# A change to a kernel

A Trainium2 kernel in Tile. Each change is traced through the code before it is run; then its result is given, and at the end why.

## The inputs

From the reference program:

~~~python
D_MODEL = 1024
BATCH = 1
SEQ = 512
DEPTH = 1
HEAD_DIM = 64
ROPE_DIM = HEAD_DIM // 4
ROPE_THETA = 500000.0
NORM_EPS = 1e-6
ATTN_SCALE = HEAD_DIM ** -0.5
NSA_HEADS = 8
NSA_GROUPS = 2
NSA_REP = NSA_HEADS // NSA_GROUPS
CMP_LEN = 32
CMP_STRIDE = 16
CMP_HIDDEN = 256
SEL_BLOCK = 64
SEL_TOPN = 8
WINDOW = 512
WIN_QBLOCK = 128
NSA_QCHUNK = 64
MOBA_HEADS = 8
MOBA_BLOCK = 256
MOBA_TOPK = 3
MOBA_QCHUNK = 16
PAD_MULT = 256
D_FF = ((-(-8 * D_MODEL // 3)) + 255) // 256 * 256
PLE_DIM = 256
IN_SPLITS = ((NSA_HEADS * HEAD_DIM,) + (NSA_GROUPS * HEAD_DIM,) * 6 + (3 * NSA_HEADS,)
             + (MOBA_HEADS * HEAD_DIM,) * 3 + (D_MODEL, D_MODEL))
IN_COLS = sum(IN_SPLITS)
IN_CUTS = tuple(int(c) for c in np.cumsum(IN_SPLITS)[:-1])
kernel_name = 'hybrid_nsa_moba_swiglu_ple'
_drawn_inputs = setup_inputs
def setup_inputs(seed: int = 0) -> dict:
    key = jax.random.key(seed)
    ks = jax.random.split(key, 25)
    def normal(k, shape, scale):
        return jax.random.normal(k, shape, jnp.float32) * scale
    def gain(k, n):
        return 1.0 + 0.1 * jax.random.normal(k, (DEPTH, n), jnp.float32)
    L, dh = DEPTH, HEAD_DIM
    nsa_w, moba_w = NSA_HEADS * dh, MOBA_HEADS * dh
    return {
        'x': normal(ks[0], (BATCH, SEQ, D_MODEL), 1.0),
        'p': normal(ks[1], (DEPTH, BATCH, SEQ, PLE_DIM), 1.0),
        'positions': jnp.tile(jnp.arange(SEQ, dtype=jnp.int32)[None, :], (BATCH, 1)),
        'g_mix': gain(ks[2], D_MODEL),
        'w_in': normal(ks[3], (L, D_MODEL, IN_COLS), D_MODEL ** -0.5),
        'nsa_q_gain': gain(ks[4], dh),
        'nsa_kc_gain': gain(ks[5], dh),
        'nsa_ks_gain': gain(ks[6], dh),
        'nsa_kw_gain': gain(ks[7], dh),
        'nsa_pe_k': normal(ks[8], (L, CMP_LEN, dh), 0.1),
        'nsa_pe_v': normal(ks[9], (L, CMP_LEN, dh), 0.1),
        'nsa_ck_w1': normal(ks[10], (L, CMP_LEN * dh, CMP_HIDDEN), (CMP_LEN * dh) ** -0.5),
        'nsa_ck_w2': normal(ks[11], (L, CMP_HIDDEN, dh), CMP_HIDDEN ** -0.5),
        'nsa_cv_w1': normal(ks[12], (L, CMP_LEN * dh, CMP_HIDDEN), (CMP_LEN * dh) ** -0.5),
        'nsa_cv_w2': normal(ks[13], (L, CMP_HIDDEN, dh), CMP_HIDDEN ** -0.5),
        'moba_q_gain': gain(ks[14], dh),
        'moba_k_gain': gain(ks[15], dh),
        'w_up_nsa': normal(ks[16], (L, nsa_w, D_MODEL), nsa_w ** -0.5),
        'w_up_moba': normal(ks[17], (L, moba_w, D_MODEL), moba_w ** -0.5),
        'w_out': normal(ks[18], (L, D_MODEL, D_MODEL), D_MODEL ** -0.5),
        'g_ffn': gain(ks[19], D_MODEL),
        'w_ffn_in': normal(ks[20], (L, D_MODEL, 2 * D_FF), D_MODEL ** -0.5),
        'w_ffn_out': normal(ks[21], (L, D_FF, D_MODEL), D_FF ** -0.5),
        'g_ple': gain(ks[22], D_MODEL),
        'w_ple_gate': normal(ks[23], (L, D_MODEL, D_MODEL), D_MODEL ** -0.5),
        'w_ple_proj': normal(ks[24], (L, PLE_DIM, D_MODEL), PLE_DIM ** -0.5),
    }
def setup_inputs(seed=0):
    import zlib
    import numpy as np
    out = dict(_drawn_inputs(seed))
    spreads = {}
    factors = {'nsa_q_gain': 7.878,
     'nsa_kc_gain': 8.0,
     'nsa_ks_gain': 8.0,
     'nsa_kw_gain': 8.0,
     'nsa_pe_k': 8.0,
     'nsa_pe_v': 4.021,
     'moba_q_gain': 7.311,
     'moba_k_gain': 7.804,
     'g_ple': 3.466}
    for name, (base, spread) in spreads.items():
        noise = np.random.default_rng([zlib.crc32(name.encode()), seed]).standard_normal(out[name].shape)
        drawn = base * np.exp(spread * noise) if base else spread * noise
        out[name] = __import__('jax').numpy.asarray(drawn.astype(out[name].dtype))
    for name, factor in factors.items():
        out[name] = (out[name] * factor).astype(out[name].dtype)
    return out
~~~

## The kernel

This version passes the check below. Parts that the changes do not touch are left out, as marked.

~~~python
from contextlib import ExitStack, nullcontext
import numpy as np
import concourse.bass as bass
import concourse.tile as tile
from concourse import mybir
from concourse._compat import with_exitstack
from concourse.masks import make_identity
F32 = mybir.dt.float32
F32R = mybir.dt.float32r
I32 = mybir.dt.int32
AF = mybir.ActivationFunctionType
OP = mybir.AluOpType
AX = mybir.AxisListType
PSUM = bass.MemoryType.PSUM
S = 512
D = 1024
KT = D // 128
QT = S // 128
DH = 64
# ... lines 20 to 26 stand in the diff
CH = 256
BIG = 1.0e30
WARM = 10
BIG_BUFS = 33
FILL_RATE = (0.95, 0.65, 80)
BEFORE_UM = 3
SCALE = "vvva"
INV_FREQ = [float.fromhex(v) for v in (
    "0x1.0000000000000p+0", "0x1.8d275e0000000p-3", "0x1.3411900000000p-5", "0x1.ddee9c0000000p-8",
    "0x1.72ba440000000p-10", "0x1.1f91f00000000p-12", "0x1.be21880000000p-15", "0x1.5a0f4e0000000p-17")]
def split_two_pi():
    from fractions import Fraction
    rest = Fraction(6283185307179586476925286766559, 10 ** 30)
    parts = []
    for _ in range(6):
        e = 0
        while rest * 2 ** e < 32:
            e += 1
        q = int(rest * 2 ** e)
        parts.append(float(Fraction(q, 2 ** e)))
        rest -= Fraction(q, 2 ** e)
    return parts
# ... lines 49 to 76 stand in the diff
            self.nc.vector.tensor_sub(l[:, a:b], t[:, a:b], h[:, a:b].bitcast(F32))
            yield
    def split(self, upto):
        while self.n_split < min(upto, len(self.units)):
            run(self.parts())
    def ahead(self):
        self.split(self.n_get + 2)
    def get(self, key):
        i = self.n_get
        assert self.units[i][0] == key, (self.units[i][0], key)
        self.n_get += 1
        self.split(i + self.depth)
        self.load(i + 6)
        return self.done.pop(i)
def run(gen):
    for _ in gen:
        pass
def weave(main, side, ratio=1.0, later=None, turn=0):
    acc, alive = 0.0, True
    for n, _ in enumerate(main):
        acc += ratio if later is None or n < turn else later
        while acc >= 1.0 and alive:
            acc -= 1.0
            try:
                next(side)
            except StopIteration:
                alive = False
        yield
    if alive:
        yield from side
def delay(gen, n):
    for _ in range(n):
        yield
    yield from gen
def chain(*gens):
    for g in gens:
        yield from g
def ordered(pattern, **gens):
    for c in pattern:
        if c != ".":
            next(gens[c], None)
        yield
    for g in gens.values():
        run(g)
def steps(gen, n):
    for _ in range(n):
        next(gen, None)
class Slabs:
    def __init__(self, make, name, dt=F32R):
        self.make, self.name, self.dt, self.tiles = make, name, dt, {}
    def tile(self, i):
        if i not in self.tiles:
            self.tiles[i] = self.make(f"{self.name}{i}", self.dt)
        return self.tiles[i]
    def __getitem__(self, k):
        return self.tile(k // 2)[:, k % 2, :]
@with_exitstack
def hybrid_kernel(ctx: ExitStack, tc: tile.TileContext, a, out):
    nc = tc.nc
    cp = ctx.enter_context(tc.tile_pool(name="cp", bufs=1))
    big = ctx.enter_context(tc.tile_pool(name="big", bufs=BIG_BUFS))
    wp = ctx.enter_context(tc.tile_pool(name="wp", bufs=3))
    pp = ctx.enter_context(tc.tile_pool(name="pp", bufs=3))
    sp = ctx.enter_context(tc.tile_pool(name="sp", bufs=5))
    ps = ctx.enter_context(tc.tile_pool(name="ps", bufs=1, space=PSUM))
# ... lines 142 to 147 stand in the diff
        return t.rearrange("p a b -> p (a b)")
    def slabs(name, dt=F32R):
        return Slabs(t4, name, dt)
    def t2(name, dt=F32):
        return sp.tile([128, 512], dt, name=name, tag="t2")
    def t5(name, dt=F32):
        return pp.tile([128, 1280], dt, name=name, tag="t5")
    def bank(name, tag, dt=F32):
        return ps.tile([128, 512], dt, name=name, tag=tag, bufs=2)
    def four(name, tags):
        return [bank(f"{name}{t}", tags[t // 2]) for t in range(QT)]
    def small(name, shape, dt=F32, bufs=2):
        return sp.tile(shape, dt, name=name, tag=name.rstrip("0123456789_"), bufs=bufs)
    def mixed(*names):
        for i in range(4):
            for nm in names:
                yield (nm, i), a[nm][i], {"cb": 512, "cc": 560}.get(nm, 1024)
    units = [*mixed("qm")]
    units += [(("kvc", i), a["kvc"][i], 1024) for i in range(2)]
    units += [*mixed("km", "k1"), *mixed("cb"), *mixed("v1", "qn"), *mixed("cc"), *mixed("vm")]
# ... lines 168 to 183 stand in the diff
    gv = cp.tile([128, 3, KT], F32, name="gv")
    A.dma_start(gv, a["gv"])
    pos_i = cp.tile([128, 5], I32, name="pos_i")
    A.dma_start(pos_i, a["pos"])
    xin = slabs("xin", F32)
    xh, xl = slabs("xh"), slabs("xl")
    def norm_split(src, gain, h, l):
        return (A.activation(h, src, AF.Copy, scale=gain).ins,
                V.scalar_tensor_tensor(l, src, gain, h.bitcast(F32), op0=OP.mult, op1=OP.subtract).ins)
    ssum = cp.tile([128, 512], F32, name="ssum")
    def add_square(src, first):
        if first:
            A.activation(ssum, src, AF.Square)
        else:
            q = t2("sqx")
            A.activation(q, src, AF.Square)
            G.tensor_tensor(ssum, ssum, q, op=OP.add)
    ones = cp.tile([128, 128], F32, name="ones")
    V.memset(ones, 1.0)
    wb = bank("warm", "v")
    for _ in range(WARM):
        T.matmul(wb[:, 0:128], ones, ones, start=True, stop=True)
    for kt in range(KT):
        nc.sync.dma_start(xin[kt], a["xT"][kt])
        if kt in (0, 3, 5):
            W.load(W.n_raw + 1)
    first = W.parts()
    next(first)
    for kt in range(KT):
        in_order = norm_split(xin[kt], gv[:, 0, kt:kt + 1], xh[kt], xl[kt])
        if kt == 0:
            with tc.issue_after(in_order[0]):
                next(first)
    xn = [t4(f"xn{tt}", F32) for tt in range(QT)]
    sq = cp.tile([128, QT], F32, name="sq")
    for tt in range(QT):
        nc.sync.dma_start(flat(xn[tt]), a["xN"][tt])
        A.activation(flat(xn[tt]), flat(xn[tt]), AF.Square, accum_out=sq[:, tt:tt + 1])
    hg = cp.tile([128, 6, 16], F32, name="hg")
    nc.sync.dma_start(hg, a["hg"].rearrange("(o h) d -> o h d", o=1).broadcast_to([128, 6, 16]))
    kg = cp.tile([128, 6], F32, name="kg")
    nc.sync.dma_start(kg[0:64], a["hgT"])
    pe = cp.tile([128, 2, 16], F32, name="pe")
    nc.sync.dma_start(pe, a["pe"])
    ident = cp.tile([128, 128], F32, name="ident")
    make_identity(nc, ident)
    identr = cp.tile([128, 128], F32R, name="identr")
    V.tensor_copy(identr, ident)
    pos_sum = cp.tile([64, 64], F32, name="pos_sum")
    V.tensor_copy(pos_sum, ident[0:64, 0:64])
    G.affine_select(pos_sum, pos_sum, pattern=[[0, 64]], base=-31, channel_multiplier=1,
                    compare_op=OP.not_equal, fill=1.0)
    half_neg = cp.tile([128, 32], F32, name="half_neg")
# ... lines 237 to 246 left out
        G.affine_select(t, t, pattern=[[128, t.shape[1]], [-16, NCMP]], base=-31, channel_multiplier=1,
                        compare_op=OP.is_ge, fill=f)
    cs2 = cp.tile([128, 5, 16], F32, name="cs2")
    sn2 = cp.tile([128, 5, 16], F32, name="sn2")
    def rope_tables():
# ... lines 252 to 267 left out
        ab = small("rb_", [128, 5, 8], bufs=1)
# ... lines 269 to 274 left out
    def rms_stats(name, tags="ss", sums=None):
        if sums is None:
            sums = bank(name + "b", tags[0])[:, :QT]
            for i in range(QT):
                T.matmul(sums[:, i:i + 1], ssum[:, i * 128:(i + 1) * 128], ones[:, 0:1], start=True, stop=True)
        ms = small("ms_", [128, QT])
        V.tensor_scalar(ms, sums, 1.0 / D, EPS, op0=OP.mult, op1=OP.add)
        rn = cp.tile([128, QT], F32, name=name + "rn")
        G.tensor_tensor(rn, ms, half_neg[:, :QT], op=OP.pow)
        rhn = cp.tile([128, QT], F32, name=name + "rh")
        V.tensor_scalar(rhn, rn, 0.5, None, op0=OP.mult)
        c = bank(name + "c", tags[1])
        dg = t2("dg")
        for i in range(QT):
            V.tensor_scalar(dg[:, i * 128:(i + 1) * 128], ident, rhn[:, i:i + 1], None, op0=OP.mult)
            T.matmul(c[:, i * 128:(i + 1) * 128], ones, dg[:, i * 128:(i + 1) * 128], start=True, stop=True)
        rb = cp.tile([128, 512], F32, name="rb", tag="rb", bufs=1)
        V.tensor_copy(rb, c)
        return rb, rn, rhn
    def natural(nm, n, banks):
        for u in range(4):
            wh, wl = W.get((nm, u))
            for tt in range(QT):
                sl = slice(tt * 128, (tt + 1) * 128)
                for j in range(2):
                    kt = 2 * u + j
                    h, l = xh[kt], xl[kt]
                    mh, ml = wh[:, j * n:(j + 1) * n], wl[:, j * n:(j + 1) * n]
# ... lines 303 to 308 left out
    def tmm(o, wh, wl, j, h, l, start, stop):
        sl = slice(j * 128, (j + 1) * 128)
        with tc.issue_after(anchors[-1]) if anchors else nullcontext():
            T.matmul(o, wh[:, sl], h, start=start, stop=False)
            T.matmul(o, wh[:, sl], l, start=False, stop=False)
            T.matmul(o, wl[:, sl], h, start=False, stop=stop)
    def ttile(key, o):
        wh, wl = W.get(key)
        for kt in range(KT):
            tmm(o, wh, wl, kt, xh[kt], xl[kt], kt == 0, kt == KT - 1)
            yield
    def head_norm(srcs, nh, np_, groups, rn=None, tt0=0, tables=None):
# ... lines 321 to 325 left out
        for g in groups:
# ... lines 327 to 330 left out
            ss, f = (small(nm, [128, 16])[p, :w] for nm in ("ss_", "hf_"))
# ... lines 332 to 362 left out
    tts = lambda tt: slice(tt * 128, (tt + 1) * 128)
    def split_turned(src, hl, gain):
        g = None if gain is None else gain[src[1]]
        x, hi, lo = src[0], hl[src[1]], hl[slice(64, 128) if src[1].start == 0 else slice(0, 64)]
# ... lines 367 to 402 left out
    nat = natural("qm", 512, qm_b)
# ... lines 404 to 410 left out
    G.affine_select(kgs, kgs, pattern=[[0, 6]], base=-16, channel_multiplier=1, compare_op=OP.is_ge, fill=1.0)
# ... lines 412 to 414 left out
    V.tensor_tensor(r20, rn0, rn0, op=OP.mult)
# ... lines 416 to 426 left out
    QM, KM, QN = slabs("QM"), slabs("KM"), slabs("QN")
# ... lines 428 to 448 left out
        V.scalar_tensor_tensor(kt_, o, 2.0, rb0, op0=OP.mult, op1=OP.mult)
# ... lines 450 to 472 left out
    def kv_chunk(banks, i, gi, tag):
        W.ahead()
        for tt in range(QT):
# ... lines 476 to 483 left out
        e, raw = (t2(nm).rearrange("p (k n) -> p k n", k=QT) for nm in ("kve", "kvr"))
        for tt in range(QT):
# ... lines 486 to 495 left out
    def hidden(nm, tag):
        o = bank(nm + "hid", tag)
        for u in range(4):
            wh, wl = W.get((nm + "1", u))
# ... lines 500 to 521 left out
    def cmp_kv(i, nm, tag):
# ... lines 523 to 526 left out
        th = t2("cth")[:, :128]
# ... lines 528 to 530 left out
        bv = th.rearrange("p (m c) -> p m c", m=2)
# ... lines 532 to 565 left out
    def cmp_scores():
        cd = t4("CD", F32)
        for half in range(2):
# ... lines 569 to 589 left out
            sv = s.rearrange("p (q h) -> p q h", q=2)
# ... lines 591 to 603 left out
    def beside(nat, ahead, after, side, wait):
        side = delay(side, wait)
# ... lines 606 to 621 left out
    side = ordered("fk.h.kh.c.hckh.c.c", f=finish(rest[1:]), h=heads(km_t, KM, "a", kg[:, 5:6]), c=cmp_kv(0, "k", "a"), k=kn)
# ... lines 623 to 626 left out
    side = ordered("ff", f=finish(rest))
# ... lines 628 to 631 left out
    side = ordered("khkhchch.c......kss.ss.ss.s.s", c=cmp_kv(1, "v", "a"), h=qn_h, k=kn, s=cmp_scores())
# ... lines 633 to 642 left out
    marks = []
    mark = cp.tile([128, 24], F32, name="mark")
    P_OFF = [0, 128, 384, 768]
    def attention(jobs):
# ... lines 647 to 649 left out
        def score(job, st, qts):
            b = bank("sb", "s")
            off = 0
            for qt in qts:
# ... lines 654 to 660 left out
                V.tensor_tensor_reduce(out=p, in0=o, in1=big_mask[:, 512 - n:512], op0=OP.add, op1=OP.min,
                                       scale=1.0, scalar=3.0e38, accum_out=st["m"][:, qt:qt + 1])
# ... lines 663 to 677 left out
        def turn(job, st, kbs):
            b = bank("pt", "b")
            off = 0
            for kb in kbs:
                st["off", kb] = off
                for qt in range(kb, QT):
                    last = T.transpose(b[:, off:off + 128],
# ... lines 685 to 696 left out
        def apply(job, st, kb):
# ... lines 698 to 700 left out
            cols = slice(st["off", kb], st["off", kb] + S - kb * 128)
# ... lines 702 to 711 left out
        for i in range(len(jobs) + 2):
# ... lines 713 to 736 left out
            if prev:
                turn(*prev, (1, 3))
                yield
                turn(*prev, (2,))
                apply(*prev, 0)
                yield
                apply(*prev, 1)
                apply(*prev, 3)
                yield
            old, prev = prev, cur
        anchors.clear()
    YM, YN = [slabs("YMh"), slabs("YMl")], [slabs("YNh"), slabs("YNl")]
    def k_of(src, name, j):
        return lambda: swap(src(), name, A), lambda: (src()[:, j, :], swaps[name][:, j, :])
    jobs = []
    for h in range(8):
        i, hh = divmod(h, 4)
        prep, k = k_of(lambda h=h: KM.tile(h // 2), f"M{h // 2}", h % 2)
        jobs.append(dict(h=h, first=True, last=True, q=QM[h], prep=prep, k=k, dst=YM, gate=None, cmp=None,
                         v=lambda kb, i=i, hh=hh: VM[i][kb // 2][:, kb % 2, hh]))
    for h in range(8):
        g = h // 4
        for kind in range(2):
            prep, k = k_of(lambda kind=kind: KN[kind], f"N{kind}", g)
            jobs.append(dict(h=h, first=kind == 0, last=kind == 1, q=QN[h], prep=prep, k=k, dst=YN,
                             gate=ginv[:, :, 3 * h + 1 + kind], cmp=(VC[:, h, :], g),
                             v=lambda kb, kind=kind, g=g: VN[kind][:, kb, g, :]))
    def up(nm, Y, done):
        for i in range(4):
            wh, wl = W.get((nm, i))
            os = []
            for j in range(2):
                o = bank(nm + "o", "a")
                os.append(o)
                for kt in range(4):
                    tmm(o, wh, wl, j * 4 + kt, Y[0][kt], Y[1][kt], kt == 0, kt == 3)
                    yield
                done(2 * i + j, o)
    def up_moba_done(o, b):
        t = GT[8 + o]
        V.scalar_tensor_tensor(t, t, 1.0, b, op0=OP.add, op1=OP.mult)
    VMt = [[t4(f"VM{i}{k}") for k in range(2)] for i in range(2)]
    VM = [[flat(VMt[i][k]).rearrange("p (k h d) -> p k h d", k=2, d=128) for k in range(2)] for i in range(2)]
    vm_b = four("vm", "sv")
    nat = natural("vm", 512, vm_b)
    att = attention(jobs)
    for n in range(16):
        next(nat)
        next(side, None)
        if n >= 12:
            tt = n - 12
# ... lines 788 to 809 stand in the diff
        V.scalar_tensor_tensor(ta, ta, 1.0, b, op0=OP.add, op1=OP.mult)
        G.tensor_tensor(ta, ta, tb, op=OP.add)
        A.activation(MH[o], ta, AF.Copy)
        V.tensor_sub(ML[o], ta, MH[o].bitcast(F32))
    for i in range(4):
        wh, wl = W.get(("un", i))
        os = [bank("uno", "ab"[j]) for j in range(2)]
        for kts in ((range(3), range(3, 4)) if i == 0 else (range(4),)):
            for j in range(2):
                for kt in kts:
# ... lines 820 to 851 stand in the diff
        j = len(ops[nm])
        h, l = (flat(t4(f"{nm}{x}{j}")) for x in "hl")
        c = cols(j)
# ... lines 855 to 976 stand in the diff
    def nat(w):
        n = w.shape[1]
        return f(w.reshape(4, 2, 128, n).transpose(0, 2, 1, 3).reshape(4, 128, 2 * n))
    def tra(w):
        k, m = w.shape
        return f(w.reshape(k // 128, 128, m // 128, 128).transpose(2, 1, 0, 3).reshape(m // 128, 128, k))
    def grp(t, n):
        m, p, k = t.shape
# ... lines 985 to 992 stand in the diff
    hg = np.concatenate([i[n] for n in ("nsa_q_gain", "nsa_kc_gain", "nsa_ks_gain", "nsa_kw_gain",
                                        "moba_q_gain", "moba_k_gain")], axis=0)
    def pet(p):
        return p[0].reshape(16, 2, DH).transpose(1, 2, 0).reshape(128, 16)
    return dict(
        xT=f(i["x"][0].T.reshape(KT, 128, S)),
        xN=f(i["x"][0].reshape(QT, 128, D)),
        pT=f(i["p"][0, 0].T.reshape(2, 128, S)),
        pos=f(pos5),
        gv=f(np.stack([i[n][0].reshape(KT, 128).T for n in ("g_mix", "g_ffn", "g_ple")], axis=1)),
        hg=f(hg[:, 0:16]),
        hgT=f(hg.T),
        pe=f(np.stack([pet(i["nsa_pe_k"]), pet(i["nsa_pe_v"])], axis=1)),
        qn=nat(w[:, 0:512]),
        kvc=tra(w[:, 512:768]),
        cb=nat(w[:, 768:1024]),
        cc=nat(w[:, 1024:1304]),
        qm=nat(w[:, 1304:1816]),
        km=nat(w[:, 1816:2328]),
        vm=nat(w[:, 2328:2840]),
        ga=tra(w[:, g0:g0 + 2048]),
        k1=f(i["nsa_ck_w1"][0].reshape(4, 4, 128, CH).transpose(0, 2, 1, 3).reshape(4, 128, 4 * CH)),
        v1=f(i["nsa_cv_w1"][0].reshape(4, 4, 128, CH).transpose(0, 2, 1, 3).reshape(4, 128, 4 * CH)),
# ... lines 1016 to 1026 stand in the diff
    from concourse.bass_utils import run_bass_kernel_spmd
    arrays = layout({k: np.asarray(v) for k, v in inputs.items()})
# ... lines 1029 to 1037 stand in the diff
~~~

## The check

Each version is built for the chip and then run in the instruction-level simulator with its race detector on. The run must end, and the outputs must be finite and agree with the reference within bounds. A version can fail by a data race, a semaphore race, a deadlock, NaN or inf, wrong values, a read of memory that it has not written, or a refusal by the build. The simulator fills memory that was never written with NaN and refuses most reads of bytes that still belong to an earlier tile. Tile gives a tile its slot at its first write; tiles of one tag take their slots in the order in which the code first writes them, while other ready work may be reordered; a deadlock over slots is found when the kernel is built.

## Change 1, to the kernel above

~~~diff
--- before.py
+++ after.py
@@ -20,7 +20,10 @@
 DFF = 2816
 NF = DFF // 128
 HF = NF // 2
-FQ = 4 * HF * 128
+FQ = HF * 512
+NP = NF // 2
+IQ = NP * 1024
+I_SUMS = [(i * 2048, min(IQ, (i + 1) * 2048)) for i in range(6)]
 F_ORDER = ("f11", "f12", "fs2", "fs1", "fs3", "fs4", "f22")
 EPS = 1e-6
 NCMP = 32
@@ -49,28 +52,43 @@
 class Weights:
     def __init__(self, nc, pool, units):
         self.nc, self.pool, self.units = nc, pool, units
-        self.raw, self.done = {}, {}
+        self.raw, self.done, self.kept = {}, {}, {}
         self.n_raw = self.n_split = self.n_get = 0
         self.depth = 2
     def load(self, upto):
         while self.n_raw < min(upto, len(self.units)):
             i = self.n_raw
-            src, n = self.units[i][1], self.units[i][2]
-            t = self.pool.tile([128, 1024], F32, name=f"wr{i}", tag="wr", bufs=3)
+            self.n_raw += 1
+            key, src, n, how = self.unit(i)
+            if src is None:
+                continue
+            make = self.other if how.get("keep") else self.raw_tile
+            t = make(f"wr{i}")
             for a, b in self.pieces(i, n):
                 self.nc.sync.dma_start(t[:, a:b], src[:, a:b])
             self.raw[i] = t
-            self.n_raw += 1
+    def unit(self, i):
+        u = self.units[i]
+        return u if len(u) == 4 else (*u, {})
+    def raw_tile(self, name):
+        return self.pool.tile([128, 1024], F32, name=name, tag="wr", bufs=3)
+    def half_tiles(self, i):
+        return [self.pool.tile([128, 1024], F32R, name=f"w{x}{i}", tag=f"w{x}", bufs=4) for x in "hl"]
     def pieces(self, i, n):
         return [(0, n // 2), (n // 2, n)] if i == 0 else [(0, n)]
     def parts(self):
         i = self.n_split
         self.load(i + 1)
         self.n_split += 1
-        n = self.units[i][2]
-        t = self.raw.pop(i)
-        h = self.pool.tile([128, 1024], F32R, name=f"wh{i}", tag="wh", bufs=4)
-        l = self.pool.tile([128, 1024], F32R, name=f"wl{i}", tag="wl", bufs=4)
+        key, src, n, how = self.unit(i)
+        if src is None:
+            t, more = (self.kept.pop(k) for k in how["sum"])
+            self.nc.vector.tensor_tensor(t[:, :n], t[:, :n], more[:, :n], op=OP.add)
+        else:
+            t = self.raw.pop(i)
+        if how.get("keep"):
+            self.kept[key] = t
+        h, l = how["tiles"](i) if "tiles" in how else self.half_tiles(i)
         self.done[i] = (h, l)
         for a, b in self.pieces(i, n):
             self.nc.scalar.activation(h[:, a:b], t[:, a:b], AF.Copy)
@@ -142,6 +160,8 @@
     dp = ctx.enter_context(tc.tile_pool(name="dp", bufs=1, space=bass.MemoryType.DRAM))
     V, A, G, T = nc.vector, nc.scalar, nc.gpsimd, nc.tensor
     fs = {nm: dp.tile([128, FQ], F32, name=nm) for nm in ("fs1", "fs2", "fs3", "fs4")}
+    gs = {nm: dp.tile([128, IQ], F32, name=nm) for nm in ("gs1", "gs3")}
+    ppd = [dp.tile([128, D], F32, name=f"ppd{i}") for i in range(QT)]
     def t4(name, dt=F32R):
         return big.tile([128, 2, 512], dt, name=name, tag="t4")
     def flat(t):
@@ -168,16 +188,26 @@
     units += [(("ga", i), a["ga"][i], 1024) for i in (*range(8, 16), *range(BEFORE_UM))]
     units += [(("um", i), a["um"][i], 1024) for i in range(4)]
     units += [(("ga", i), a["ga"][i], 1024) for i in range(BEFORE_UM, 8)]
-    for nm, c in (("un", 4), ("wo", 8), ("fi", 44)):
-        units += [((nm, i), a[nm][i], 1024) for i in range(c)]
+    units += [(("un", i), a["un"][i], 1024) for i in range(4)]
+    units += [((f"wo{n}", i), a[f"wo{n}"][i], 1024) for n in range(2) for i in range(3)]
+    units += [((f"wo{n}", 3), a[f"wo{n}"][3], 1024) for n in range(2)]
+    units += [(("pj", i), a["pj"][i], 1024) for i in range(2)]
+    for p in range(NP):
+        for nm, src in (("g11", a["g11"]), ("s1", gs["gs1"]), ("s2", ("s1", "g11")), ("g12", a["g12"]),
+                        ("s3", gs["gs3"]), ("s4", ("s2", "g12")), ("g22", a["g22"])):
+            if isinstance(src, tuple):
+                units.append(((nm, p), None, 1024, dict(sum=[(k, p) for k in src], keep=nm == "s2")))
+            else:
+                units.append(((nm, p), src[:, p * 1024:(p + 1) * 1024], 1024, dict(keep=nm in ("g11", "s1", "g12"))))
     for nm in F_ORDER:
         src = fs[nm] if nm in fs else a[nm]
         for i in range(6):
             n = 1024 if i < 5 else FQ - 5120
             units.append(((nm, i), src[:, i * 1024:i * 1024 + n], n))
-    units += [(("pj", i), a["pj"][i], 1024) for i in range(2)]
-    units += [(("pg", i), a["pg"][i], 1024) for i in range(8)]
+    more_halves = dict(tiles=lambda i: [flat(t4(f"w{x}{i}")) for x in "hl"])
+    units += [((f"pg{n}", i), a[f"pg{n}"][i], 1024, more_halves if n == 0 else {}) for n in range(2) for i in range(4)]
     W = Weights(nc, wp, units)
+    W.other = lambda name: t5(name)[:, :1024]
     warm = cp.tile([128, 1], F32, name="warm")
     V.memset(warm, 0.0)
     A.activation(warm, warm, AF.Sin)
@@ -788,22 +818,33 @@
             for i in range(2):
                 put_v(vm_b[tt][:, i * 256:(i + 1) * 256], rn0[:, tt:tt + 1], VM[i][tt // 2][:, tt % 2])
     run(nat)
-    def weight_sums():
-        def parts(dst, src, **kw):
-            for i in range(4):
-                c = slice(i * HF * 128, (i + 1) * HF * 128)
-                with tc.issue_after(marks[-1]):
-                    G.dma_start(fs[dst][:, c], (fs[src] if src in fs else a[src])[:, c], **kw)
-                yield
-        for dst, base in (("fs1", "f21"), ("fs3", "f21"), ("fs2", "f11"), ("fs4", "f12")):
-            yield from parts(dst, base)
-        for dst, more in (("fs1", "f22"), ("fs3", "f11"), ("fs2", "fs1"), ("fs4", "fs2")):
-            yield from parts(dst, more, accum_op=OP.add)
+    def transfer(dst, src, **kw):
+        with tc.issue_after(marks[-1]):
+            G.dma_start(dst, src, **kw)
+    def in_sums():
+        for c0, c1 in I_SUMS:
+            c = slice(c0, c1)
+            for dst in ("gs1", "gs3"):
+                transfer(gs[dst][:, c], a["g21"][:, c])
+                yield
+            for dst, more in (("gs1", "g22"), ("gs3", "g11")):
+                transfer(gs[dst][:, c], a[more][:, c], accum_op=OP.add)
+                yield
+    def out_sums():
+        parts = [slice(i * HF * 128, (i + 1) * HF * 128) for i in range(4)]
+        for dst, base in (("fs1", "f21"), ("fs2", "f11"), ("fs3", "f21"), ("fs4", "f12")):
+            for c in parts:
+                transfer(fs[dst][:, c], a[base][:, c])
+                yield
+        for dst, more in (("fs1", "f22"), ("fs2", "fs1"), ("fs3", "f11"), ("fs4", "fs2")):
+            for c in parts:
+                transfer(fs[dst][:, c], (fs[more] if more in fs else a[more])[:, c], accum_op=OP.add)
+                yield
     fill = chain(gates(8, 16), gates(0, BEFORE_UM), up("um", YM, up_moba_done), gates(BEFORE_UM, 8))
     steps(fill, 4)
     steps(att, 1)
     steps(fill, 4)
-    run(weave(weave(weave(att, fill, *FILL_RATE), side, 0.2), delay(weight_sums(), 8), 0.2))
+    run(weave(weave(weave(att, fill, *FILL_RATE), side, 0.2), delay(in_sums(), 6), 0.2))
     MH, ML = slabs("MH"), slabs("ML")
     def up_nsa_done(o, b):
         ta, tb = GT[o], GT[8 + o]
@@ -820,32 +861,101 @@
                     tmm(os[j], wh, wl, j * 4 + kt, YN[0][kt], YN[1][kt], kt == 0, kt == 3)
         for j in range(2):
             up_nsa_done(2 * i + j, os[j])
-    X2 = slabs("X2", F32)
-    for i in range(4):
-        nc.sync.dma_start(X2.tile(i), a["xT"][2 * i:2 * i + 2].rearrange("k p t -> p k t"))
-    xh, xl = slabs("x2h"), slabs("x2l")
-    def residual(o, b, scale, gi):
-        t = X2[o]
-        V.scalar_tensor_tensor(t, b, scale, t, op0=OP.mult, op1=OP.add)
-        norm_split(t, gv[:, gi, o:o + 1], xh[o], xl[o])
-        add_square(t, o == 0)
-    w01 = [W.get(("wo", o)) for o in range(2)]
-    b01 = [bank("wob", "sv"[o]) for o in range(2)]
-    for kts in (range(6), range(6, 8)):
-        for o in range(2):
-            for kt in kts:
-                tmm(b01[o], *w01[o], kt, MH[kt], ML[kt], kt == 0, kt == 7)
-    for o in range(2):
-        residual(o, b01[o], 0.5, 1)
-    for o in range(2, 8):
-        wh, wl = W.get(("wo", o))
-        b = bank("wob", "ab"[o % 2])
-        for kt in range(8):
-            tmm(b, wh, wl, kt, MH[kt], ML[kt], kt == 0, kt == 7)
-        residual(o, b, 0.5, 1)
+    X2 = [flat(t4(f"X2{tt}", F32)) for tt in range(QT)]
+    for tt in range(QT):
+        nc.sync.dma_start(X2[tt], a["xN"][tt])
+    seen = set()
+    def mm(o, b, sth, stl, mh, ml, stop):
+        T.matmul(o, sth, mh, start=b.name not in seen, stop=False, skip_group_check=True)
+        seen.add(b.name)
+        T.matmul(o, sth, ml, start=False, stop=False, skip_group_check=True)
+        T.matmul(o, stl, mh, start=False, stop=stop, skip_group_check=True)
+    def normed(c, name):
+        ss, rn = (small(f"{nm}_", [128, 2]) for nm in ("xs", "xr"))
+        xs = [flat(t4(f"{name}{tt}", F32)) for tt in (2 * c, 2 * c + 1)]
+        for i in range(2):
+            A.activation(xs[i], X2[2 * c + i], AF.Square, accum_out=ss[:, i:i + 1])
+        V.tensor_scalar(ss, ss, 1.0 / D, EPS, op0=OP.mult, op1=OP.add)
+        G.tensor_tensor(rn, ss, half_neg[:, :2], op=OP.pow)
+        for i in range(2):
+            A.activation(xs[i], X2[2 * c + i], AF.Copy, scale=rn[:, i:i + 1])
+        return xs
+    def turned_x(xs, tag, put):
+        for u in range(4):
+            b = bank("tx", tag)
+            for j in range(2):
+                for i in range(2):
+                    T.transpose(b[:, j * 256 + i * 128:j * 256 + i * 128 + 128],
+                                xs[i][:, (2 * u + j) * 128:(2 * u + j) * 128 + 128], ident)
+            for j in range(2):
+                put(2 * u + j, b[:, j * 256:j * 256 + 256])
+    wob = [four("wo0", "sv"), four("wo1", "ab")]
+    def wo_part(n, u, w, tt):
+        for j in range(2):
+            kt = 2 * u + j
+            mh, ml = (x[:, j * 512:(j + 1) * 512] for x in w)
+            mm(wob[n][tt], wob[n][tt], MH[kt][:, tts(tt)], ML[kt][:, tts(tt)], mh, ml, kt == 7)
+    for n in range(2):
+        for u in range(3):
+            w = W.get((f"wo{n}", u))
+            for tt in range(QT):
+                wo_part(n, u, w, tt)
+    w3 = [W.get((f"wo{n}", 3)) for n in range(2)]
+    B = [[flat(t4(f"B{k}{c}", F32)) for c in range(2)] for k in range(2)]
+    op = {}
+    def split_x(nm, src):
+        h, l = op[nm] = [flat(t4(f"x{nm}{x}")) for x in "hl"]
+        A.activation(h, src, AF.Copy)
+        V.tensor_sub(l, src, h.bitcast(F32))
+    def put_b(c):
+        def put(kt, src):
+            A.activation(B[kt // 4][c][:, kt % 4 * 256:kt % 4 * 256 + 256], src, AF.Copy, scale=gv[:, 1, kt:kt + 1])
+        return put
+    xs = [None, None]
+    for tt in range(QT):
+        for n in range(2):
+            wo_part(n, 3, w3[n], tt)
+        for n in range(2):
+            x = X2[tt][:, n * 512:(n + 1) * 512]
+            V.scalar_tensor_tensor(x, wob[n][tt], 0.5, x, op0=OP.mult, op1=OP.add)
+        if tt % 2:
+            xs[tt // 2] = normed(tt // 2, "xs")
+    turned_x(xs[0], "b", put_b(0))
+    split_x("11", B[0][0])
+    split_x("21", B[1][0])
+    pin = t5("pin")[:, :1024].rearrange("p (k t) -> p k t", k=2)
+    nc.sync.dma_start(pin, a["pT"].rearrange("k p t -> p k t"))
+    PIh, PIl = t4("PIh"), t4("PIl")
+    A.activation(PIh, pin, AF.Copy)
+    V.tensor_sub(PIl, pin, PIh.bitcast(F32))
+    def pj_part(n):
+        w = W.get(("pj", n))
+        for tt in range(QT):
+            b = bank("pjb", "va"[tt % 2])
+            for kt in range(2):
+                mh, ml = (x[:, kt * 512:(kt + 1) * 512] for x in w)
+                mm(b, b, PIh[:, kt, tts(tt)], PIl[:, kt, tts(tt)], mh, ml, kt == 1)
+            t = t2("pps")
+            A.activation(t, b, AF.Copy)
+            nc.sync.dma_start(ppd[tt][:, n * 512:(n + 1) * 512], t)
+    pj_part(0)
+    pj_part(1)
+    turned_x(xs[1], "b", put_b(1))
+    t1x, t2x = (flat(t4(f"x{nm}", F32)) for nm in ("t1", "t2"))
+    V.tensor_tensor(t1x, B[0][0], B[0][1], op=OP.subtract)
+    split_x("t1", t1x)
+    V.tensor_tensor(B[0][1], B[1][1], B[0][1], op=OP.subtract)
+    V.scalar_tensor_tensor(t2x, B[0][0], -1.0, B[0][1], op0=OP.mult, op1=OP.subtract)
+    split_x("t2", t2x)
+    split_x("t3", B[0][1])
+    split_x("22", B[1][1])
+    V.scalar_tensor_tensor(B[1][0], t2x, -1.0, B[1][0], op0=OP.mult, op1=OP.subtract)
+    split_x("t4", B[1][0])
     HB = {}
-    for nm in ("11", "12", "21", "22"):
-        HB[nm] = [t4(f"H{nm}{j}", F32).rearrange("p a b -> p (a b)") for j in range(3)]
+    def hb(c, j):
+        if (c, j) not in HB:
+            HB[c, j] = flat(t4(f"H{c}{j}", F32))
+        return HB[c, j]
     cols = lambda j: slice(0, 1024 if j < 2 else (HF - 8) * 256)
     ops = {nm: [] for nm in F_ORDER}
     def split_op(nm, src):
@@ -855,122 +965,147 @@
         A.activation(h[:, c], src[:, c], AF.Copy)
         V.tensor_sub(l[:, c], src[:, c], h[:, c].bitcast(F32))
         ops[nm].append((h, l))
-    def combos(j):
+    def in_product(key, p, b, nm):
+        w = W.get((key, p))
+        h, l = op[nm]
+        for q in range(2):
+            for kt in range(4):
+                wh, wl = (x[:, (q * 4 + kt) * 128:(q * 4 + kt) * 128 + 128] for x in w)
+                xh, xl = (x[:, kt * 256:kt * 256 + 256] for x in (h, l))
+                o = b[:, q * 256:q * 256 + 256]
+                T.matmul(o, wh, xh, start=b.name not in seen, stop=False, skip_group_check=True)
+                seen.add(b.name)
+                T.matmul(o, wh, xl, start=False, stop=False, skip_group_check=True)
+                T.matmul(o, wl, xh, start=False, stop=kt == 3, skip_group_check=True)
+    def copied(b, name):
+        t = t2(name)
+        A.activation(t, b, AF.Copy)
+        return t
+    def gated(g, b):
+        th = t2("th")
+        V.tensor_tensor(g, g, b, op=OP.add)
+        A.activation(th, g, AF.Tanh, scale=0.5)
+        V.scalar_tensor_tensor(g, th, 1.0, g, op0=OP.add, op1=OP.mult)
+    def put_h(c, p, z, u):
+        if p == 5:
+            for q in range(2):
+                V.tensor_tensor(hb(f"{q + 1}{c}", 2)[:, 512:768], z[:, q * 256:q * 256 + 256], u[:, q * 256:q * 256 + 256], op=OP.mult)
+        else:
+            r, kt = divmod(2 * (p if p < 5 else p - 6), 10)
+            r = p // 6
+            V.tensor_tensor(hb(f"{r + 1}{c}", kt // 4)[:, kt % 4 * 256:kt % 4 * 256 + 512], z, u, op=OP.mult)
+    sums = out_sums()
+    mark2 = cp.tile([128, NP], F32, name="mark2")
+    for p in range(NP):
+        X, Y, Z = bank("fx", "s"), bank("fy", "v"), bank("fz", "a")
+        in_product("g11", p, X, "11")
+        gl = copied(X, "gl")
+        in_product("s1", p, Z, "t1")
+        uh = copied(Z, "uh")
+        in_product("s2", p, X, "t2")
+        gh = copied(X, "gh")
+        in_product("g12", p, Y, "21")
+        gated(gl, Y)
+        in_product("s3", p, X, "t3")
+        V.tensor_tensor(uh, X, uh, op=OP.add)
+        in_product("s4", p, Z, "22")
+        gated(gh, Z)
+        put_h(2, p, gh, uh)
+        in_product("g22", p, X, "t4")
+        put_h(1, p, gl, X)
+        marks.append(G.tensor_copy(mark2[:, p:p + 1], gh[:, 0:1]).ins)
+        steps(sums, 4)
+        if p in (1, 3, 5):
+            split_op("f11", hb("11", p // 2))
+        if p in (7, 9, 10):
+            split_op("f12", hb("21", (p - 6) // 2))
+    run(sums)
+    T1, T2 = {}, {}
+    def first(j):
         c = cols(j)
-        b11, b12, b21, b22 = (HB[nm][j][:, c] for nm in ("11", "12", "21", "22"))
-        t1, t2_ = (flat(t4(f"T{x}{j}", F32)) for x in "12")
-        def first():
-            V.tensor_tensor(t1[:, c], b11, b12, op=OP.subtract)
-            V.tensor_tensor(b12, b22, b12, op=OP.subtract)
-            V.scalar_tensor_tensor(t2_[:, c], b11, -1.0, b12, op0=OP.mult, op1=OP.subtract)
-            split_op("fs2", t2_)
-        def last():
-            V.scalar_tensor_tensor(b21, t2_[:, c], -1.0, b21, op0=OP.mult, op1=OP.subtract)
-        return first, last, t1
-    for m in range(NF):
-        bg, bu = bank("fg", "a"), bank("fu", "b")
-        if m == 0:
-            w0 = W.get(("fi", 0))
-            w1 = W.get(("fi", 1))
-            for kt in range(7):
-                tmm(bg, *w0, kt, xh[kt], xl[kt], kt == 0, False)
-            for kt in range(7):
-                tmm(bu, *w1, kt, xh[kt], xl[kt], kt == 0, False)
-            tmm(bg, *w0, 7, xh[7], xl[7], False, True)
-            tmm(bu, *w1, 7, xh[7], xl[7], False, True)
-            rb1, _, _ = rms_stats("st1")
-        else:
-            for b, i in ((bg, 0), (bu, 1)):
-                wh, wl = W.get(("fi", 2 * m + i))
-                for kt in range(KT):
-                    tmm(b, wh, wl, kt, xh[kt], xl[kt], kt == 0, kt == KT - 1)
-        zg, th, u = t2("zg"), t2("th"), t2("u")
-        V.tensor_tensor(zg, bg, rb1, op=OP.mult)
-        A.activation(th, zg, AF.Tanh)
-        V.scalar_tensor_tensor(u, bu, 2.0, rb1, op0=OP.mult, op1=OP.mult)
-        V.scalar_tensor_tensor(zg, th, 1.0, zg, op0=OP.add, op1=OP.mult)
-        r, kt = divmod(m, HF)
-        j, k = divmod(kt, 4)
-        for c in range(2):
-            t = slice(c * 256, (c + 1) * 256)
-            G.tensor_tensor(HB[f"{r + 1}{c + 1}"][j][:, k * 256:(k + 1) * 256], zg[:, t], u[:, t], op=OP.mult)
-        if k == 3 or kt == HF - 1:
-            split_op(("f11", "f12")[r], HB[f"{r + 1}1"][j])
-    more = [combos(j) for j in range(3)]
-    prepare = [lambda j=j: more[j][0]() for j in range(3)]
-    prepare += [lambda j=j: split_op("fs1", more[j][2]) for j in range(3)]
-    prepare += [lambda j=j: split_op("fs3", HB["12"][j]) for j in range(3)]
-    prepare += [lambda j=j: split_op("fs4", HB["22"][j]) for j in range(3)]
-    prepare += [more[j][1] for j in range(3)]
-    prepare += [lambda j=j: split_op("f22", HB["21"][j]) for j in range(3)]
+        b11, b12, b22 = (hb(nm, j)[:, c] for nm in ("11", "12", "22"))
+        T1[j], T2[j] = (flat(t4(f"T{x}{j}", F32)) for x in "12")
+        V.tensor_tensor(T1[j][:, c], b11, b12, op=OP.subtract)
+        V.tensor_tensor(b12, b22, b12, op=OP.subtract)
+        V.scalar_tensor_tensor(T2[j][:, c], b11, -1.0, b12, op0=OP.mult, op1=OP.subtract)
+        split_op("fs2", T2[j])
+    def last(j):
+        b21 = hb("21", j)[:, cols(j)]
+        V.scalar_tensor_tensor(b21, T2[j][:, cols(j)], -1.0, b21, op0=OP.mult, op1=OP.subtract)
+    prepare = [lambda j=j: first(j) for j in range(3)]
+    prepare += [lambda j=j: split_op("fs1", T1[j]) for j in range(3)]
+    prepare += [lambda j=j: split_op("fs3", hb("12", j)) for j in range(3)]
+    prepare += [lambda j=j: split_op("fs4", hb("22", j)) for j in range(3)]
+    prepare += [lambda j=j: last(j) for j in range(3)]
+    prepare += [lambda j=j: split_op("f22", hb("21", j)) for j in range(3)]
     FX, FY, FZ = ([bank(f"f{t}{i}", t) for i in range(2)] for t in "sva")
-    seen = set()
     def product(nm, banks):
-        w = None
-        for n in range(4 * HF):
-            o, kt = divmod(n, HF)
-            if n % 8 == 0:
-                w = W.get((nm, n // 8))
-                if n and prepare:
-                    prepare.pop(0)()
-            b = banks[o // 2]
-            h, l = (t[:, kt % 4 * 256:kt % 4 * 256 + 256] for t in ops[nm][kt // 4])
-            c = b[:, o % 2 * 256:o % 2 * 256 + 256]
-            wh, wl = (t[:, n % 8 * 128:n % 8 * 128 + 128] for t in w)
-            for i, (x, y) in enumerate(((wh, h), (wh, l), (wl, h))):
-                T.matmul(c, x, y, start=b.name not in seen, stop=kt == HF - 1 and i == 2, skip_group_check=True)
-                seen.add(b.name)
-    def add_to(row, hi, banks, op):
-        for i in range(2):
-            t = X2.tile(2 * row + i)[:, :, 256 * hi:256 * hi + 256]
-            V.tensor_tensor(t, t, banks[i].rearrange("p (o t) -> p o t", o=2), op=op)
-    xh, xl = slabs("x3h"), slabs("x3l")
-    def row_done(row):
-        for o in range(4 * row, 4 * row + 4):
-            norm_split(X2[o], gv[:, 2, o:o + 1], xh[o], xl[o])
-            add_square(X2[o], o == 0)
+        for u in range(6):
+            w = W.get((nm, u))
+            if u and prepare:
+                prepare.pop(0)()
+            for j in range(2 if u < 5 else 1):
+                kt = 2 * u + j
+                mh, ml = (x[:, j * 512:(j + 1) * 512] for x in w)
+                for t in range(2):
+                    h, l = (x[:, kt % 4 * 256 + t * 128:kt % 4 * 256 + t * 128 + 128] for x in ops[nm][kt // 4])
+                    mm(banks[t], banks[t], h, l, mh, ml, kt == HF - 1)
+    def add_to(row, c, banks, scale):
+        for t in range(2):
+            x = X2[2 * c + t][:, row * 512:(row + 1) * 512]
+            V.scalar_tensor_tensor(x, banks[t], scale, x, op0=OP.mult, op1=OP.add)
+    X3h, X3l = ([[flat(t4(f"x3{x}{c}{k}")) for k in range(2)] for c in range(2)] for x in "hl")
+    def put_x3(c):
+        def put(kt, src):
+            s_ = slice(kt % 4 * 256, kt % 4 * 256 + 256)
+            h, l = X3h[c][kt // 4][:, s_], X3l[c][kt // 4][:, s_]
+            A.activation(h, src, AF.Copy, scale=gv[:, 2, kt:kt + 1])
+            V.scalar_tensor_tensor(l, src, gv[:, 2, kt:kt + 1], h.bitcast(F32), op0=OP.mult, op1=OP.subtract)
+        return put
     product("f11", FX)
-    add_to(0, 0, FX, OP.add)
+    add_to(0, 0, FX, -0.5)
     product("f12", FY)
-    add_to(0, 0, FY, OP.add)
+    add_to(0, 0, FY, -0.5)
     product("fs2", FX)
-    add_to(0, 1, FX, OP.add)
+    add_to(0, 1, FX, -0.5)
     product("fs1", FZ)
-    add_to(1, 1, FZ, OP.subtract)
+    add_to(1, 1, FZ, 0.5)
     product("fs3", FX)
-    add_to(1, 1, FX, OP.subtract)
+    add_to(1, 1, FX, 0.5)
     product("fs4", FZ)
-    add_to(0, 1, FZ, OP.add)
-    row_done(0)
+    add_to(0, 1, FZ, -0.5)
+    x3 = normed(1, "x3s")
     product("f22", FX)
-    add_to(1, 0, FX, OP.subtract)
-    row_done(1)
-    pin = t5("pin")[:, :1024].rearrange("p (k t) -> p k t", k=2)
-    nc.sync.dma_start(pin, a["pT"].rearrange("k p t -> p k t"))
-    PIh, PIl = t4("PIh"), t4("PIl")
-    A.activation(PIh, pin, AF.Copy)
-    V.tensor_sub(PIl, pin, PIh.bitcast(F32))
-    PP = slabs("PP", F32)
-    for i in range(2):
-        wh, wl = W.get(("pj", i))
-        for j in range(4):
-            b = bank("pjb", "bv"[j % 2])
-            for kt in range(2):
-                tmm(b, wh, wl, 2 * j + kt, PIh[:, kt, :], PIl[:, kt, :], kt == 0, kt == 1)
-            A.activation(PP[4 * i + j], b, AF.Copy)
-    rb2, _, _ = rms_stats("st2")
-    for o in range(8):
-        wh, wl = W.get(("pg", o))
-        b = bank("pgb", "ab"[o % 2])
-        z, y = t2("pz"), t2("po")
-        for c in ([slice(0, 512)] if o < 7 else [slice(0, 256), slice(256, 512)]):
-            for kt in range(KT):
-                tmm(b[:, c], wh, wl, kt, xh[kt][:, c], xl[kt][:, c], kt == 0, kt == KT - 1)
-            V.tensor_tensor(z[:, c], b[:, c], rb2[:, c], op=OP.mult)
-            A.activation(z[:, c], z[:, c], AF.Tanh)
-            V.scalar_tensor_tensor(z[:, c], z[:, c], 1.0, PP[o][:, c], op0=OP.add, op1=OP.mult)
-            V.scalar_tensor_tensor(y[:, c], z[:, c], 0.5, X2[o][:, c], op0=OP.mult, op1=OP.add)
-            nc.sync.dma_start(out[o][:, c], y[:, c])
+    turned_x(x3, "b", put_x3(1))
+    add_to(1, 0, FX, 0.5)
+    PP = [flat(t4(f"PP{tt}", F32)) for tt in range(QT)]
+    for tt in (2, 3, 0, 1):
+        nc.sync.dma_start(PP[tt], ppd[tt])
+    wg = {}
+    last = (1, 1)
+    for c in (1, 0):
+        for n in range(2):
+            bs = [bank("pgb", "va"[n]) for _ in range(2)]
+            for u in range(4):
+                if c == 1:
+                    wg[n, u] = W.get((f"pg{n}", u))
+            for t in range(2):
+                tt = 2 * c + t
+                parts = [slice(0, 512)] if (c, n, t) != (0, 1, 1) else [slice(0, 256), slice(256, 512)]
+                z, y = t2("pz"), t2("po")
+                for s_ in parts:
+                    for kt in range(KT):
+                        mh, ml = (x[:, kt % 2 * 512 + s_.start:kt % 2 * 512 + s_.stop] for x in wg[n, kt // 2])
+                        k_ = slice(kt % 4 * 256 + t * 128, kt % 4 * 256 + t * 128 + 128)
+                        mm(bs[t][:, s_], bs[t], X3h[c][kt // 4][:, k_], X3l[c][kt // 4][:, k_], mh, ml, kt == 7)
+                    o = slice(n * 512 + s_.start, n * 512 + s_.stop)
+                    A.activation(z[:, s_], bs[t][:, s_], AF.Tanh, scale=0.5)
+                    V.scalar_tensor_tensor(z[:, s_], z[:, s_], 1.0, PP[tt][:, o], op0=OP.add, op1=OP.mult)
+                    V.scalar_tensor_tensor(y[:, s_], z[:, s_], 0.5, X2[tt][:, o], op0=OP.mult, op1=OP.add)
+                    nc.sync.dma_start(out[tts(tt), o], y[:, s_])
+        if c == 1:
+            x3 = normed(0, "x3s")
+            turned_x(x3, "b", put_x3(0))
 def layout(i):
     f = lambda t: np.ascontiguousarray(t)
     c = f
@@ -985,8 +1120,9 @@
         return f(t.reshape(m // n, n, p, k).transpose(0, 2, 1, 3).reshape(m // n, p, n * k))
     w = i["w_in"][0]
     g0 = 1304 + 1536
-    fi = tra(i["w_ffn_in"][0])
-    fo = i["w_ffn_out"][0].reshape(2, HF, 128, 2, 4, 128)
+    fi = i["w_ffn_in"][0].reshape(2, 4, 128, 2, NP, 2, 128)
+    fo = i["w_ffn_out"][0].reshape(NF, 128, 2, 512)
+    fo = fo[[*range(11), *range(12, 22), 11]].reshape(2, HF, 128, 2, 512)
     pos = i["positions"][0]
     cend = np.minimum(np.arange(NCMP) * 16 + 31, S - 1)
     pos5 = np.concatenate([pos.reshape(QT, 128).T, np.tile(pos[cend], 4)[:, None]], axis=1)
@@ -1016,11 +1152,11 @@
         w2=f(np.stack([i[n][0].reshape(2, 128, DH) for n in ("nsa_ck_w2", "nsa_cv_w2")]).transpose(2, 0, 1, 3)),
         un=grp(tra(i["w_up_nsa"][0]), 2),
         um=grp(tra(i["w_up_moba"][0]), 2),
-        wo=tra(i["w_out"][0]),
-        fi=f(fi.reshape(2, NF, 128, D).transpose(1, 0, 2, 3).reshape(2 * NF, 128, D)),
-        **{f"f{r + 1}{k + 1}": f(fo[k, :, :, r].transpose(1, 2, 0, 3).reshape(128, FQ)) for r in range(2) for k in range(2)},
-        pj=grp(tra(i["w_ple_proj"][0]), 4),
-        pg=tra(i["w_ple_gate"][0]),
+        **{f"wo{n}": nat(i["w_out"][0][:, n * 512:(n + 1) * 512]) for n in range(2)},
+        **{f"g{r + 1}{k + 1}": f(fi[k, :, :, r].transpose(1, 2, 3, 0, 4).reshape(128, IQ)) for r in range(2) for k in range(2)},
+        **{f"f{r + 1}{k + 1}": f(fo[k, :, :, r].transpose(1, 0, 2).reshape(128, FQ)) for r in range(2) for k in range(2)},
+        pj=f(i["w_ple_proj"][0].reshape(2, 128, 2, 512).transpose(2, 1, 0, 3).reshape(2, 128, 1024)),
+        **{f"pg{n}": nat(i["w_ple_gate"][0][:, n * 512:(n + 1) * 512]) for n in range(2)},
     )
 def kernel(**inputs):
     import concourse.bacc as bacc
@@ -1029,9 +1165,8 @@
     nc = bacc.Bacc("TRN2", target_bir_lowering=False, num_devices=1, dynamic_dma_scratch_size=1024)
     args = {k: nc.dram_tensor(k, v.shape, mybir.dt.from_np(v.dtype), kind="ExternalInput").ap()
             for k, v in arrays.items()}
-    out = nc.dram_tensor("out", (KT, 128, S), F32, kind="ExternalOutput").ap()
+    out = nc.dram_tensor("out", (S, D), F32, kind="ExternalOutput").ap()
     with tile.TileContext(nc, schedule_with_timeline_sim=True) as tc:
         hybrid_kernel(tc, args, out)
     r = run_bass_kernel_spmd(nc, [arrays], core_ids=[0])
-    y = r.results[0]["out"].reshape(D, S).T
-    return np.ascontiguousarray(y).reshape(1, S, D)
+    return np.asarray(r.results[0]["out"]).reshape(1, S, D)
~~~

### Trace

1. Hunks in diff order.
- Constants: `FQ = HF * 512` = 5632 (as before), `NP` = 11, `IQ` = 11264, `I_SUMS` of six ranges. `BIG_BUFS = 33` stays.
- `Weights`: 4-field units, units without a source (`sum`), kept raw tiles from `other` (tag `t5`, 3 slots), optional `tiles`.
- DRAM tiles `gs1`, `gs3`, `ppd`.
- Unit list: `wo0`/`wo1`, `pj`, seven units per `p`, the F products, `pg0`/`pg1`; `pg0` halves come from tag `t4`.
- `in_sums`, `out_sums`: GpSimd DMAs, some accumulating.
- Residual now natural (`X2` per token tile); `normed`, `turned_x`, `wo_part` on all eight banks; `split_x` and `op` operands in `t4`; `pj` results to DRAM.
- FFN input as a seven-product scheme over 11 trips; banks tags `s`, `v`, `a`; `HB` made lazily in `t4`.
- FFN output, PLE gate, layout and output shape rewritten.

2. Does the get order match the units? The gets run un; wo0 0..2; wo1 0..2; wo0 3; wo1 3; pj 0, 1; then g11, s1, s2, g12, s3, s4, g22 per `p`; then f11, f12, fs2, fs1, fs3, fs4, f22; then pg0 0..3, pg1 0..3. The list is built in the same order, so the assertion in `get` holds.

3. Do three `t5` slots hold the kept tiles? With g11(p) at index b, `get(b)` splits through b+1 and `get(b+1)` through b+2, where s2 pops g11. g11(p+1), index b+7, is loaded at `get(b+2)`, after that sum. s1(p+1), index b+8, is loaded at `get(b+3)`, while s1(p) and g12(p) still wait for s4, split at `get(b+4)`. The DMA waits; s4's inputs g12 (b+3) and s2 were already loaded, and g22 (b+6) was issued at `get(b+1)`, so nothing s4 needs stands behind it. At the start, g11(0), s1(0) and `pin` take the three slots, and g12(0) waits for `pin`, freed by `PIh`/`PIl`, which need no weights. This closes.

4. Is the algebra right? Let row 1 of the weights be seen as negated. `t1x` = B11-B12, `B[0][1]` becomes B22-B12, `t2x` = -B11-(B22-B12). X after g11 and s2 is minus U2 of that negated matrix; adding Z after s1 and s4 gives the true gate for tokens 256..511. `uh` = X after s3 + s1·t1 gives minus the up value; X after g22·t4 gives minus up for the first half. `gated` yields 2·silu, so H is -2h. `add_to(0, ...)` uses -0.5 and `add_to(1, ...)` +0.5, against add and subtract before. The signs agree.

5. Does the hidden order agree? For p = 0..4, `put_h` fills half 1, positions 0..9. p = 5 puts m=10 in half 1 and m=11 in half 2, both at position 10 (`512:768` of j=2). p = 6..10 puts m=12..21 in half 2, positions 0..9. Layout `[*range(11), *range(12, 22), 11]` says the same.

6. PSUM accumulation: each of X and Z starts once and is then continued. The Trainium skill's PSUM page says the first flagged matmul clears the bits of the whole bank, so the second column half overwrites where its bits are clear. The later products accumulate as step 4 needs. `b.name not in seen` needs names distinct per tile, although `bank("fx", "s")` repeats one; whether the builder makes them distinct is not printed, so no finding rests on it.

7. Does tag `t4` (`big` pool, 33 slots) hold the new set? Live tiles when the `p` loop starts:
- `X2`: four `flat(t4(f"X2{tt}", F32))`, read and written until the end. 4.
- `op`: "11", "21", "t1", "t2", "t3", "22", "t4", each `[flat(t4(f"x{nm}{x}")) for x in "hl"]`. 14. Every one is read again in each trip up to p = 10.
- `B`, `t1x`, `t2x`, `xs`, `PIh`, `PIl` have had their last readers by then and free up.
That is 18.

8. Running the trips:
- p=0: `put_h(2)` makes H12,0 and `put_h(1)` makes H11,0: 20.
- p=1: splits `f11` j=0 into two tiles: 22.
- p=2, 3: H12,1 and H11,1, then split j=1: 26.
- p=4: kt=8, so H12,2 and H11,2: 28.
- p=5: q=1 adds H22,2 and H21,2: 30. Then `split_op("f11", hb("11", 2))`: 32.
- p=6: r=1, kt=0. `put_h(2)` first-writes H22,0: 33. `put_h(1)` first-writes H21,0: the 34th.

9. Can any of the 33 be released before that write? The eight H tiles of c=1 and c=2 made up to p=5, and H22,0, are read by `first(j)` or later work after the loop. The six f11 halves are read by `product("f11", FX)`, after the loop. `X2` is last read at the output. The only others are the 14 `op` tiles, which need all products of p = 7..10.

10. Could PE run ahead to p=10 and free them? The blocked instruction is `V.tensor_tensor(hb(...21...0...), z, u)` with `u` = X of p=6, so that bank of tag `s` stays held. Tag `s` has `bufs=2`: X of p=7 may take the other bank, but its last reader writes `hb("21", 0)` too, so X of p=8 needs a bank that p=6 or p=7 holds. So g11 of p=8 cannot start, no `op` tile reaches its last reader, and the write waits for tiles that wait for it. The cycle does not depend on timing, because first writes of tag `t4` go in code order.

11. Did the earlier code exceed 33 too? Before: `X2` 4, `x2h`/`x2l` 8, H up to 12, f11 and f12 halves. After m=18 this is 32 (4+8+10+6+4), and m=19 adds two more H tiles, 34. There the blocked writer is GpSimd reading `zg` and `u` in SBUF, and the `fg`/`fu` banks are already read; five `t2` slots let m=20 go on and the two banks per tag let the m=21 matmuls run. Those free the eight x2 tiles. Here the blocked instruction itself holds the bank, and four further trips are required rather than two.

12. Remaining places, briefly. `prepare` has 18 entries, popped five per product, so the fs2 entries are ready in f11 and f22's in the fourth product; `last` is rebound to a tuple only afterwards. `pg1` keeps four `wh`/`wl` pairs, as many as the slots. The first `marks[-1]` rests on lines left out of `attention`. The split last output half in one bank is serialised by Tile.

13. Weighing: the slot cycle at p=6 is certain on every schedule and is found at build, before any value is computed. Name uniqueness in step 6 could only show later. The forecast is a deadlock over the 33 slots of tag `t4`, the 34th tile being `hb("21", 0)`.

Verdict before the run: it deadlocks (chance of passing: 5 in 100).

### Result

The version deadlocked.

~~~text
DeadlockException: Deadlock detected!
Tile H210_6324 (needed by I-6325, InstTensorTensor from kernel.py::996) is waiting for a slot of tag 't4' of pool 'big' (bufs=33); all of that tag's slots are held by H110_4904, H111_5376, H112_5848, H120_4872, H121_5344, H122_5816, H212_6085, H220_6292, H222_6052, X20_4201, X21_4202, X22_4203, X23_4204, f11h0_5144, f11h1_5616, f11h2_6092, f11l0_5145, f11l1_5617, f11l2_6093, x11h_4515, x11l_4516, x21h_4519, x21l_4520, x22h_4666, x22l_4667, xt1h_4652, xt1l_4653, xt2h_4658, xt2l_4659, xt3h_4662, xt3l_4663, xt4h_4671, xt4l_4672.
Tile fx_6568 (needed by I-6575, InstMatmult from kernel.py::976) is waiting for a slot of tag 's' of pool 'ps' (bufs=2); all of that tag's slots are held by fx_6096, fx_6331.
Tile wr142_7000 (needed by I-7001, InstDMACopy from kernel.py::68) is waiting for a slot of tag 'wr' of pool 'wp' (bufs=3); all of that tag's slots are held by wr130_6606, wr135_6770, wr137_6837.
Tile wh130_6730 (needed by I-6732, InstActivation from kernel.py::94) is waiting for a slot of tag 'wh' of pool 'wp' (bufs=4); all of that tag's slots are held by wh124_6528, wh126_6602, wh128_6666, wh129_6701.
Tile wr138_6869 (needed by I-6870, InstDMACopy from kernel.py::68) is waiting for a slot of tag 't5' of pool 'pp' (bufs=3); all of that tag's slots are held by wr131_6638, wr132_6670, wr134_6734.
If the tiles on a line above must be live at the same time, raise bufs= for their tag or give some of them another tag.
  line 1169, in kernel: with tile.TileContext(nc, schedule_with_timeline_sim=True) as tc:
~~~

## Trying a fix

Steps 7 to 10 found this fault. The message confirms them: `H210_6324` waits while the 33 `t4` slots hold 4 `X2`, 14 operand, 9 `H` and 6 `f11` tiles, and `fx_6568` waits behind `fx_6096` and `fx_6331`. The early calls of `split_op` in the `p` loop are what a repair can defer.

~~~diff
--- before.py
+++ after.py
@@ -1016,8 +1016,10 @@
         marks.append(G.tensor_copy(mark2[:, p:p + 1], gh[:, 0:1]).ins)
         steps(sums, 4)
-        if p in (1, 3, 5):
-            split_op("f11", hb("11", p // 2))
-        if p in (7, 9, 10):
-            split_op("f12", hb("21", (p - 6) // 2))
+        if p == 1:
+            split_op("f11", hb("11", 0))
+    for j in (1, 2):
+        split_op("f11", hb("11", j))
+    for j in range(3):
+        split_op("f12", hb("21", j))
     run(sums)
     T1, T2 = {}, {}
~~~

The loop now needs 4 `X2`, 14 operand, 12 `H` and 2 `f11` tiles, 32 of 33, so all products of p = 10 can run and free 14. The ten deferred halves then bring 28, the count with which the old output phase began. Its `prepare` tiles wait for `f11` and `f12` products, which already have their operands. The risks are values or a race in the rewritten parts, never yet run, and the message's other tags, which look like consequences. Chance of passing: 80 in 100.

The patched version passed the check.

The run confirms that 33 slots suffice once ten of the twelve `f11` and `f12` halves come after the loop; the patched version was not run on a chip. The patch cures the fault for the check and keeps the products and sums of the change. It gives up having those five splits placed among the trips. Moving the `f12` calls alone could not have helped, since the loop stops at p = 6, before the first of them at p = 7. The run shows no other place to mend.

## Why change 1 failed

The rule, shown by the message: the first write of a tile waits for a free slot of its tag, so tiles whose last readers stand behind that write must fit in `bufs` together with it. Before the change, the multiply into `HB` read SBUF tiles and held no PSUM bank, so the matmuls that released the input slabs could still run. The `wr`, `wh` and `t5` lines of the message are likely consequences.

On a chip. The build stops while the instructions are being ordered, so no program exists and nothing reaches a chip.

The trace in hindsight. The forecast was right, for the right cause. Steps 7 to 10 decided it, and their count agrees with the message.

The message settles that `B`, `t1x`, `t2x`, `PIh` and `PIl` had been released. On the name doubt of step 6, the message prints `fx_6096`, `fx_6331` and `fx_6568` for three tiles that the code names `fx`, and the patched version, which keeps `b.name not in seen`, passed. Step 12 left the first `marks[-1]` to left-out lines.

To carry over. When a rewritten loop keeps operands live through its last trip and adds result tiles of the same tag, count the live tiles trip by trip against `bufs`. Check too whether the blocked write itself holds a PSUM bank that the releasing trips need.
